# A change to a kernel

A Trainium2 kernel in raw Bass. Each change is traced through the code before it is run; then its result is given, and at the end why.

## The inputs

From the reference program:

~~~python
D_MODEL = 1024
BATCH = 1
SEQ = 256
DEPTH = 2
N_META = 16
HEAD_DIM = 64
A_Q_HEADS = D_MODEL // HEAD_DIM
A_KV_HEADS = A_Q_HEADS // 4
IDX_HEADS = 8
IDX_DIM = 64
B_HEADS = D_MODEL // HEAD_DIM
D_FF = 4 * D_MODEL
BLOCK = 128
TOPK_MAX = 256
ROPE_THETA = 10000.0
EPS = 1e-6
N_A = DEPTH // 2
N_B = DEPTH - N_A
A_Q_W = A_Q_HEADS * HEAD_DIM
A_KV_W = A_KV_HEADS * HEAD_DIM
IDX_Q_W = IDX_HEADS * IDX_DIM
A_SPLITS = (A_Q_W, A_Q_W + A_KV_W, A_Q_W + 2 * A_KV_W,
            A_Q_W + 2 * A_KV_W + IDX_Q_W, A_Q_W + 2 * A_KV_W + IDX_Q_W + IDX_DIM)
A_IN_W = A_SPLITS[-1] + IDX_HEADS
B_W = B_HEADS * HEAD_DIM
KV_IN_W = 2 * B_W + B_HEADS
N_MIXERS = 2
N_CONV_LAYERS = (DEPTH + N_MIXERS - 1) // N_MIXERS
N_ATTN_LAYERS = DEPTH // N_MIXERS
CONV_WIDTH = 3
ATT_HEADS = 8
ATT_HEAD_DIM = D_MODEL // (2 * ATT_HEADS)
Q_BLOCK = 128
PEER_HEADS = 8
PEER_KEYS = 128
PEER_N_EXPERTS = PEER_KEYS * PEER_KEYS
PEER_TOPK = 16
PEER_QK_DIM = 256
PEER_HALF = PEER_QK_DIM // 2
def setup_inputs(seed=0):
    out = dict(first_inputs(seed))
    for name, value in second_inputs(seed + 1).items():
        if name != "x":
            out[name + "_2"] = value
    return out
def setup_inputs(seed=0):
    import zlib
    import numpy as np
    out = dict(_drawn_inputs(seed))
    spreads = {}
    factors = {'a_q_gain': 8.0,
     'a_k_gain': 8.0,
     'kv_norm': 6.09,
     'kv_k_gain': 8.0,
     'b_q_gain': 8.0,
     'attn_subln_g_2': 23.29}
    for name, (base, spread) in spreads.items():
        noise = np.random.default_rng([zlib.crc32(name.encode()), seed]).standard_normal(out[name].shape)
        drawn = base * np.exp(spread * noise) if base else spread * noise
        out[name] = __import__('jax').numpy.asarray(drawn.astype(out[name].dtype))
    for name, factor in factors.items():
        out[name] = (out[name] * factor).astype(out[name].dtype)
    return out
~~~

## The kernel

This version passes the check below. Parts that the changes do not touch are left out, as marked.

~~~python
import math
from contextlib import ExitStack
import numpy as np
import concourse.bass as bass
from concourse import mybir
F32 = mybir.dt.float32
F32R = mybir.dt.float32r
U32 = mybir.dt.uint32
ALU = mybir.AluOpType
ACT = mybir.ActivationFunctionType
AX = mybir.AxisListType
P = 128
D = 1024
KC = D // P
SEQ = 256
N_META = 16
T = SEQ + N_META
FF = 4 * D
HD = 64
HEADS = 16
TILE_N = 512
# ... lines 22 to 25 left out
GONE = -3.0e38
TOPK = 64
# ... lines 28 to 35 left out
SLOTS = PEER_HEADS * PK
RING = 8
# ... lines 38 to 40 left out
ROWS = [(0, N_META), (N_META, P), (N_META + P, P)]
# ... lines 42 to 45 left out
G_F, G_BK, G_BV, G_BQ, G_BOUT = 23, 24, 26, 28, 30
# ... lines 47 to 50 left out
VEC = {}
def _vec_layout():
    at = 0
# ... lines 54 to 62 left out
    at = 0
# ... lines 64 to 69 left out
def build(nc, xT_in, w_stream, ada_w, tab_in, vec_in, alibi_in, subkeys, experts, lam_in, subln_in, out):
    ctx = ExitStack()
    with ctx:
        def sb(name, shape, dt=F32):
            return ctx.enter_context(nc.sbuf_tensor(name, shape, dt))
        def sem(name):
            return ctx.enter_context(nc.semaphore(name))
        def twin(name, shape, at):
            return nc.alloc_sbuf_tensor_at(name, shape, F32R, offset=at)
        at = -(-nc.sbuf_base // 32) * 32
# ... lines 80 to 83 left out
        at = -(-nc.sbuf_base // 32) * 32
        hT = sb("hT", [P, KC, T])
        hTl = twin("hTl", [P, KC, T], at)
        hTh = sb("hTh", [P, KC, T], F32R)
# ... lines 88 to 93 left out
        ident_r = sb("ident_r", [P, P], F32R)
        negsel_r = sb("negsel_r", [P, 16], F32R)
# ... lines 96 to 100 left out
        banks = [ctx.enter_context(nc.psum_tensor(f"bank{i}", [P, TILE_N], F32)) for i in range(8)]
        def carve(start):
            at = [start]
            def take(*shape, dt=F32):
                n = int(np.prod(shape))
                ap = arena[:, at[0]:at[0] + n]
                at[0] += n
                assert at[0] <= ARENA, at[0]
                if dt is U32:
                    ap = ap.bitcast(dt)
                if len(shape) == 1:
                    return ap
                names = "abcd"[:len(shape)]
                return ap.rearrange(f"p ({' '.join(names)}) -> p {' '.join(names)}",
                                    **{k: s for k, s in zip(names, shape)})
            take.at = at
            return take
# ... lines 118 to 125 left out
        ATT = first.at[0]
# ... lines 127 to 132 left out
        m = carve(ATT)
        qA = m(8, T)
        kA = m(2, T)
        vA = m(3, 256)
        wiA = m(16)
# ... lines 138 to 155 stand in the diff
        cth = arena_twin("cth", [P, T], m.at[0])
        m(T)
# ... lines 158 to 174 stand in the diff
        RINGN = RING * 2 * D
        g_ring = arena[:, 0:RINGN].rearrange("p (r n) -> p r n", r=RING)
        peer = carve(RINGN)
        pqT = peer(2, 2, SEQ)
        hrow = peer(2, D)
# ... lines 180 to 247 left out
        def vcol(name, i=0, n=1):
            at, _ = VEC[name]
            return vec[:, at + i:at + i + n]
        ident, ones = table("ident"), table("ones")
        causal = table("causal")
# ... lines 253 to 258 left out
        hn_hi, hn_split, kv_hi, kv_split = sem("hn_hi"), sem("hn_split"), sem("kv_hi"), sem("kv_split")
        ot_split, h1_hi, h1_split = sem("ot_split"), sem("h1_hi"), sem("h1_split")
        mod_hi, mod_split, zc_hi, zc_split = sem("mod_hi"), sem("mod_split"), sem("zc_hi"), sem("zc_split")
        lin_done = sem("lin_done")
        sq_ready, ss_ready, rt_ready, hn_ready = sem("sq_ready"), sem("ss_ready"), sem("rt_ready"), sem("hn_ready")
        res_done = sem("res_done")
        dve_seq, act_seq, pool_seq = sem("dve_seq"), sem("act_seq"), sem("pool_seq")
        ki_roped, wi_ready, qi_roped, v_ready = sem("ki_roped"), sem("wi_ready"), sem("qi_roped"), sem("v_ready")
        pair_sq, pair_ss, pair_rt, pair_done = sem("pair_sq"), sem("pair_ss"), sem("pair_rt"), sem("pair_done")
# ... lines 268 to 275 stand in the diff
        silu_done, ada_summed, ada_red, ada_ready = sem("silu_done"), sem("ada_summed"), sem("ada_red"), sem("ada_ready")
        mod_ready, xa_ready = sem("mod_ready"), sem("xa_ready")
        conv_copied, conv_z, conv_ready = sem("conv_copied"), sem("conv_z"), sem("conv_ready")
        xn_ready, mean_done, xc_done, sq2_done, var_done, rt2_done, ln_done = (
            sem("xn_ready"), sem("mean_done"), sem("xc_done"), sem("sq2_done"), sem("var_done"), sem("rt2_done"),
            sem("ln_done"))
        hrow_done, hrow_copied, pq_copied, sk_done, sc_copied = (
            sem("hrow_done"), sem("hrow_copied"), sem("pq_copied"), sem("sk_done"), sem("sc_copied"))
        ts_shift, ts_exp, idx_ready, gate_ready = sem("ts_shift"), sem("ts_exp"), sem("idx_ready"), sem("gate_ready")
        g_landed = [sem(f"g_landed{r}") for r in range(RING)]
        slot_used = [sem(f"slot_used{r}") for r in range(RING)]
        dot_done, diag_ready, f_copied, ft_done = (
            sem("dot_done"), sem("diag_ready"), sem("f_copied"), sem("ft_done"))
        d_qk, d_v, d_s, d_smd, d_nm, d_exp, d_ad, d_ptd, d_ptc, d_pvd, d_oc, d_sqd, d_ssd, d_rtd, d_on = (
            sem("d_qk"), sem("d_v"), sem("d_s"), sem("d_smd"), sem("d_nm"), sem("d_exp"), sem("d_ad"), sem("d_ptd"),
# ... lines 291 to 302 stand in the diff
        def _(sp):
            sp.dma_start(xT[:, :, :], xT_in).then_inc(x_landed, 16)
# ... lines 305 to 316 left out
        def _(pool):
# ... lines 318 to 377 left out
        def _(pe):
# ... lines 379 to 387 left out
            def chunk(g, c, dst, rhs, ready=None):
                pe.wait_ge(lo_done, CPT * g + c + 1)
                for kc in range(KC):
                    if ready:
                        ready(kc)
                    last = mm3(dst, wparts(g, kc, c * P, (c + 1) * P), rhs(kc), kc == 0, kc == KC - 1)
                last.then_inc(lin_done, 1)
            def rows(g, c0, n, dst, lhs, inc):
                pe.wait_ge(lo_done, CPT * g + -(-(c0 + n) // P))
                for kc in range(KC):
                    last = mm3(dst, lhs(kc), wparts(g, kc, c0, c0 + n), kc == 0, kc == KC - 1)
                if inc:
                    last.then_inc(lin_done, inc)
            def after(sem_, n):
                return lambda kc: pe.wait_ge(sem_, n + kc + 1)
            def norm_sums(i, n0):
                if i:
                    pe.wait_ge(ada_ready, i)
                for kc in range(KC):
                    pe.wait_ge(sq_ready, 8 * i + kc + 1)
# ... lines 408 to 477 stand in the diff
                        if g > g0:
                            pe.wait_ge(res_done, done0 + c + 1)
                        chunk(g, c, banks[c][:, 0:n], rhs)
            def mlp(layer, n0):
                n = T - n0
                g0 = G_W1[layer]
                rhs = parts(hTh, hTl, n0, T)
                def up(p, s, wait):
                    for c in range(CPT):
# ... lines 487 to 489 left out
                        for kc in range(KC):
                            if not wait and c == 0:
                                pe.wait_ge(hn_split, 8 * (1, 3)[layer] + kc + 1)
                            last = mm3(banks[c][:, 0:n], wparts(g0 + s, kc, c * P, (c + 1) * P), rhs(kc), kc == 0,
# ... lines 494 to 551 left out
            for n in range(2 * IDX_HEADS):
                r, h = 1 + n // IDX_HEADS, n % IDX_HEADS
                q0, nq = ROWS[r]
# ... lines 555 to 558 left out
                bank = banks[4 + n % 4][:, 0:w]
# ... lines 560 to 562 left out
            for n in range(4):
# ... lines 564 to 566 left out
                elif n == 1:
                    pe.wait_ge(v_ready, 3)
                elif n == 3:
# ... lines 570 to 572 left out
                    pair_sums(n)
                chunk(g, c + 1, banks[b + 1][:, 0:T], h_all)
# ... lines 575 to 581 stand in the diff
            mlp(0, 0)
            ada_reduce(1)
# ... lines 584 to 586 left out
            for kc in range(KC):
                pe.wait_ge(kv_split, kc + 1)
                last = mm3(banks[0][0:16, 0:T], wparts(G_F, kc, 0, 16), kv_all(kc), kc == 0, kc == KC - 1)
            last.then_inc(lin_done, CPT)
# ... lines 591 to 609 left out
            for x in range(2):
                g = G_BV + x
                for half in range(2):
                    c0 = half * TILE_N // 2
                    for r, (q0, nq) in enumerate(ROWS):
                        if x and half == 0:
                            pe.wait_ge(v_ready, 3 + r + 1)
                        rows(g, c0, TILE_N // 2, banks[r][0:nq, c0:c0 + TILE_N // 2], parts(kvh, kvl, q0, q0 + nq),
                             ((0, 0, 2), (1, 0, 1))[half][r])
            pe.wait_ge(v_ready, 9)
            pe.wait_ge(hn_split, 24)
            normed_chunks(G_BQ, 8, SEQ, parts(hTh, hTl, N_META, T))
            pe.wait_ge(pair_done, 5 + 16)
# ... lines 623 to 629 stand in the diff
            mlp(1, N_META)
            ada_reduce(3)
            def layer_norm(i):
                if i == 0:
                    pe.wait_ge(ada_ready, 4)
                for kc in range(KC):
                    pe.wait_ge(xn_ready, (0, 16, 24, 40)[i] + kc + 1)
                    last = mm(banks[4][:, 0:SEQ], table("ones_mean"), xnT[:, kc], start=kc == 0, stop=kc == KC - 1)
                last.then_inc(mean_done, 1)
                for kc in range(KC):
                    pe.wait_ge(sq2_done, 8 * i + kc + 1)
                    last = mm(banks[5][:, 0:SEQ], table("ones_mean"), sq2T[:, kc], start=kc == 0, stop=kc == KC - 1)
                last.then_inc(var_done, 1)
            def peer_layer(layer):
                def slot(s):
                    t, r = s // SLOTS, s % RING
                    pe.wait_ge(diag_ready, 2 * SLOTS * layer + s + 1)
                    for b in range(2):
                        last = mm(banks[2 * t + b][:, :], diag[:, r], g_ring[:, r, D + b * TILE_N:D + (b + 1) * TILE_N],
# ... lines 649 to 743 left out
            def d_turn(n):
# ... lines 745 to 748 left out
                for kt in range(r + 1):
                    last = nc.tensor.transpose(banks[6 + n % 2][:, kt * P:(kt + 1) * P], d_a[:, n % 2, kt * P:(kt + 1) * P],
                                               ident)
                last.then_inc(d_ptd, 1)
            def d_values(n):
# ... lines 754 to 757 left out
                for kt in range(r + 1):
                    last = mm(banks[h // 4][:, (h % 4) * P:(h % 4 + 1) * P], d_at[:, n % 2, kt * P:(kt + 1) * P],
                              dv[:, kt, h * P:(h + 1) * P], start=kt == 0, stop=kt == r)
                last.then_inc(d_pvd, 1)
            N = len(items_d)
            for n in range(N + 3):
                if n < N:
                    d_scores(n)
                if 2 <= n < N + 2:
                    d_turn(n - 2)
                if n >= 3:
                    d_values(n - 3)
# ... lines 770 to 782 stand in the diff
                        pe.wait_ge(xn_ready, 24 + c + 1)
                    chunk(G_WO + x, c, banks[c][:, 0:SEQ], h2)
# ... lines 785 to 788 left out
        def _(act):
            af = nc.scalar.activation
            seq = [0]
            def link(ins):
                seq[0] += 1
                ins.then_inc(act_seq, 1)
                act.wait_ge(act_seq, seq[0])
# ... lines 796 to 808 left out
            def norm_squares(i, n0, chunks):
                for kc in chunks:
                    if i:
                        act.wait_ge(res_done, 8 * (i - 1) + kc + 1)
                    af(sqT[:, kc, n0:T], xT[:, kc, n0:T], ACT.Square).then_inc(sq_ready, 1)
# ... lines 814 to 818 left out
            def norm_root(i, n0):
                af(warm[:, :], vcol("eps", 0), ACT.Sqrt)
# ... lines 821 to 848 stand in the diff
                    act.wait_ge(h1_done, p * (2 * CPT) + (32 * layer + m + 1))
                    at = bass.ds(p * (2 * CPT) + m, 1)
                    nc.scalar.copy(h1h[:, at, 0:n], h1T[:, at, 0:n]).then_inc(h1_hi, 1)
# ... lines 852 to 891 left out
            def pair_root(n, w, scale, eps):
# ... lines 893 to 895 left out
                af(rt[:, n % 2, 0:w], banks[4 + (n % 2 if n < 5 else (n - 5) % 2)][:, 0:w], ACT.Sqrt, scale=scale,
                   bias=vcol("eps", eps)).then_inc(pair_rt, 1)
# ... lines 898 to 900 left out
            for r, (q0, nq) in enumerate(ROWS):
                act.wait_ge(lin_done, CPT * G_KV + (3, 4, 4)[r])
                src = banks[2][0:nq, 0:256] if r == 0 else banks[3][:, 256 * (r - 1):256 * r]
# ... lines 904 to 907 left out
            for n in range(2 * IDX_HEADS):
# ... lines 909 to 912 left out
                af(reluA[:, n % 2, 0:w], banks[4 + n % 4][:, 0:w], ACT.Relu).then_inc(logit_relu, 1)
            for n in range(1, 5):
                g, c = G_Q + (n - 1) // 2, 2 * ((n - 1) % 2)
                if n >= 2:
                    pair_root(n - 1, T, 1.0 / HD, 0)
                pair_squares(n, g, c, Q_BANK[n - 1])
                split_hi(g + 1, c)
# ... lines 920 to 926 stand in the diff
            hi_parts(hTh, hT, 0, T, hn_ready, hn_hi, 8)
# ... lines 928 to 931 left out
            hi_parts(hTh, hT, 0, T, hn_ready, hn_hi, 24)
# ... lines 933 to 951 left out
            for x in range(2):
                split_hi(G_BV + x + 1, 0, 2)
                split_hi(G_BV + x + 1, 1, 2)
                for r, (q0, nq) in enumerate(ROWS):
# ... lines 956 to 958 left out
                        split_hi(G_BV + x + 1, 3, CPT)
# ... lines 960 to 966 stand in the diff
            hi_parts(hTh, hT, N_META, T, hn_ready, hn_hi, 32)
# ... lines 968 to 970 left out
            def layer_norm(i):
                for kc in range(KC):
                    act.wait_ge(xc_done, 8 * i + kc + 1)
                    af(sq2T[:, kc], xnT[:, kc], ACT.Square).then_inc(sq2_done, 1)
# ... lines 975 to 1071 left out
            for n in range(N + 2):
                if n < N:
                    r, h = items_d[n]
                    w = (r + 1) * P
                    for p in range(2):
# ... lines 1077 to 1080 left out
                        af(d_p[:, k % 4, 0:w], d_sm[:, k % 4, 0:w], ACT.Exp, bias=d_nmx[:, k:k + 1],
                           accum_out=d_sum[:, k:k + 1]).then_inc(d_exp, 1)
                if n >= 2:
# ... lines 1084 to 1090 left out
                    if h == A_HEADS - 1:
                        act.wait_ge(d_pvd, x + 1)
                        for b in range(2):
                            nc.scalar.copy(d_o[:, r, b * TILE_N:(b + 1) * TILE_N], banks[b][:, :]).then_inc(d_oc, 1)
            for r in range(2):
                act.wait_ge(d_oc, 2 * r + 2)
                af(d_o2[:, r], d_o[:, r], ACT.Square).then_inc(d_sqd, 1)
            for r in range(2):
                act.wait_ge(d_ssd, r + 1)
# ... lines 1100 to 1106 stand in the diff
            split_his(G_WO + 2)
            layer_norm(2)
# ... lines 1109 to 1112 left out
        def _(dve):
            v = nc.vector
            seq = [0]
            def link(ins):
                seq[0] += 1
                ins.then_inc(dve_seq, 1)
                dve.wait_ge(dve_seq, seq[0])
            def mark(ins):
                seq[0] += 1
                ins.then_inc(dve_seq, 1)
            def settle():
                dve.wait_ge(dve_seq, seq[0])
            def split_lo(g, c, p=0):
                dve.wait_ge(hi_done, p * (2 * CPT) + (CPT * g + c + 1))
                cols = slice(c * P, (c + 1) * P)
# ... lines 1128 to 1132 left out
            def lo_part(dst, src, hi, hi_sem, n, done):
                dve.wait_ge(hi_sem, n)
                v.tensor_tensor(dst, src, hi.bitcast(F32), ALU.subtract).then_inc(done, 1)
# ... lines 1136 to 1146 left out
            def turned_lo(n, q0, nq, b):
                src = banks[6 + b][:, :].rearrange("p (c q) -> p c q", c=4)[:, :, 0:nq]
                piece = slice(4 * b, 4 * b + 4)
                lo_part(hTl[:, piece, q0:q0 + nq], src, hTh[:, piece, q0:q0 + nq], ot_copied, n + 1, ot_split)
            def rope(a, b, out_a, out_b, done):
# ... lines 1152 to 1158 left out
                v.tensor_tensor(out_b, rope_t[:, 2], rope_t[:, 3], ALU.add).then_inc(done, 1)
            def residual(g0, n0, last_of_tile):
                for x in range(2):
                    for g in range(g0 + x * last_of_tile, g0 + (x + 1) * last_of_tile - 1):
                        split_los(g + 1)
                    for c in range(CPT):
                        g = g0 + x * last_of_tile + last_of_tile - 1
                        dve.wait_ge(lin_done, CPT * g + c + 1)
# ... lines 1167 to 1232 stand in the diff
                    return h1T[:, bass.ds(p * (2 * CPT) + m, 1), 0:n].rearrange("p a n -> p (a n)")
                def hidden_lo(p, m):
                    at = bass.ds(p * (2 * CPT) + m, 1)
                    flat = lambda a: a[:, at, 0:n].rearrange("p a n -> p (a n)")
                    lo_part(flat(h1l), hidden(p, m), flat(h1h), h1_hi, p * (2 * CPT) + (32 * layer + m + 1), h1_split)
                def two(p, s, before):
# ... lines 1239 to 1283 left out
            for n in range(2 * IDX_HEADS):
# ... lines 1285 to 1289 left out
                before = scoreA[:, r - 1, 0:w] if h else causal[:, T - w:T]
                v.scalar_tensor_tensor(scoreA[:, r - 1, 0:w], reluA[:, n % 2, 0:w], wiA[:, 8 * (r - 1) + h:8 * (r - 1) + h + 1],
                                       before, ALU.mult, ALU.add).then_inc(logit_used, 1)
            dve.wait_ge(logit_used, 2 * IDX_HEADS)
            for n in range(1, 5):
                if n < 3:
                    split_lo(4, 2 * n - 2)
# ... lines 1297 to 1307 stand in the diff
            squares(0, T)
            residual(G_W2[0], 0, 4)
            ada_add(1)
            norm_scale(2, 0, [(kvT, kvh, kvl, "kv_norm", 0, kv_hi, kv_split, 0), (hT, hTh, hTl, "attn_norm", 8, hn_hi, hn_split, 16)])
            split_los(G_BK)
            dve.wait_ge(fz_done, 1)
            link(v.tensor_scalar(fz[0:16, 3], fz[0:16, 0], 0.0, None, ALU.min))
# ... lines 1315 to 1319 left out
            def chunk_norms(g0, n0, w, gain, dst):
                for x in range(8):
# ... lines 1322 to 1325 left out
                    link(v.reciprocal(rinv[:, 1, 0:w], rt[:, n % 2, 0:w]))
                    v.scalar_tensor_tensor(dst[:, x], banks[x % CPT][:, 0:w], vcol(gain), rinv[:, 1, 0:w], ALU.mult,
                                           ALU.mult).then_inc(pair_done, 1)
            chunk_norms(G_BK, 0, T, "gain_bk", kB)
            split_los(G_BV + 1)
# ... lines 1331 to 1338 stand in the diff
            squares(1, SEQ)
            residual(G_W2[1], N_META, 4)
            dve.wait_ge(ada_ready, 3)
            def modulate_chunk(i, dst, c):
                v.tensor_scalar(dst[:, c, 0:SEQ], x2[:, c], adaM[:, i, 8 + c:9 + c], adaM[:, i, c:c + 1], ALU.mult,
                                ALU.add).then_inc(mod_ready, 1)
            def modulate_lo(i, dst, c):
                lo_part(hTl[:, c, 0:SEQ], dst[:, c, 0:SEQ], hTh[:, c, 0:SEQ], mod_hi, 8 * i + c + 1, mod_split)
            def layer_norm(i, dst=None):
# ... lines 1348 to 1354 left out
                scaled = []
# ... lines 1356 to 1558 left out
            for r in range(2):
                dve.wait_ge(d_sqd, r + 1)
                v.tensor_reduce(d_ss[:, r], heads(d_o2[:, r]), AX.X, ALU.add).then_inc(d_ssd, 1)
            for r in range(2):
                dve.wait_ge(d_rtd, r + 1)
                link(v.reciprocal(d_ri[:, r], d_rt[:, r]))
                link(v.tensor_tensor(heads(d_o[:, r]), heads(d_o[:, r]),
                                     d_ri[:, r].unsqueeze(2).to_broadcast([P, A_HEADS, P]), ALU.mult))
# ... lines 1567 to 1573 stand in the diff
            layer_norm(3)
def _chunked(a):
    a = np.asarray(a).reshape(-1, KC, P)
    return a.transpose(2, 0, 1).reshape(P, -1)
def _tiles(w):
    k, n = w.shape
    w = w.reshape(k // D, KC, P, n // TILE_N, TILE_N)
    return w.transpose(3, 0, 2, 1, 4).reshape(-1, P, KC, TILE_N)
def _constants():
    tab = np.zeros((P, N_TAB), np.float32)
    def put(name, a):
        at, n = TAB[name]
        tab[:a.shape[0], at:at + n] = a
    part = np.arange(P)
# ... lines 1588 to 1592 left out
    inv = np.float32(1.0) / (np.float32(10000.0) ** (np.arange(0, HD, 2, dtype=np.float32) / np.float32(HD)))
# ... lines 1594 to 1634 left out
        at, n = VEC[name]
# ... lines 1636 to 1641 left out
    for name, src in (("gain_q", "a_q_gain"), ("gain_k", "a_k_gain")):
# ... lines 1643 to 1672 left out
~~~

## The check

Each version is built for the chip and then run in the instruction-level simulator with its race detector on. The run must end, and the outputs must be finite and agree with the reference within bounds. A version can fail by a data race, a semaphore race, a deadlock, NaN or inf, wrong values, a read of memory that it has not written, or a refusal by the build. The simulator fills memory that was never written with NaN and refuses most reads of bytes that still belong to an earlier tile.

## Change 1, to the kernel above

~~~diff
--- before.py
+++ after.py
@@ -138,18 +138,21 @@
         maskA = m(2, T)
         top8 = m(8)
         scoreA = m(2, T)
-        att_oA = carve(m.at[0])(3, D)
+        after_mask = m.at[0]
         qiA = m(4, T)
         kiA = m(2, T)
         reluA = m(2, T)
         rope_t = m(4, T)
         pairn = m(2, T)
         sq_pair = m(2, 2, T)
+        m = carve(after_mask)
+        ptA = [m(1, HEADS, N_META), m(2, HEADS, P), m(3, HEADS, P)]
+        smA, pA = m(2, 4, T), m(2, 4, T)
         m = carve(ATT)
-        att_oB = carve(ATT)(3, D)
         kvl = arena_twin("kvl", [P, KC, T], m.at[0])
         kvT = m(KC, T)
-        m = carve(ATT + 3 * D)
+        m = carve(ATT)
+        smB, pB = m(2, 4, T), m(2, 4, T)
         kB = m(8, T)
         qB = m(8, SEQ)
         cT = m(T)
@@ -158,17 +161,11 @@
         ctl = arena_twin("ctl", [P, T], m.at[0])
         m(T)
         vB = m(3, D)
-        att_o = [att_oA, att_oB]
-        m = carve(m.at[0])
-        att_sm = m(4, T)
-        att_p = m(4, T)
-        att_pt = m(2, 3 * P)
-        att_mx = m(3, 16)
-        att_nmx = m(3, 16)
-        att_sum = m(3, 16)
-        att_rs = m(3, 16)
+        ptB = m(2, 3, 4, P)
         kvh = arena_twin("kvh", [P, KC, T], m.at[0])
         m(KC, T)
+        att_sm, att_p = [smA, smB], [pA, pB]
+        att_mx, att_nmx, att_sum, att_rs = m(2, 4), m(2, 4), m(2, 4), m(2, 4)
         m = carve(FIRST)
         sq_k = m(2, T)
         fz = m(4, T)
@@ -268,8 +265,9 @@
         logit_done, logit_relu, logit_used = sem("logit_done"), sem("logit_relu"), sem("logit_used")
         ident_ready = sem("ident_ready")
         s_done, sm_done, nmx_done, exp_done = sem("s_done"), sem("sm_done"), sem("nmx_done"), sem("exp_done")
-        pt_done, pt_copied, pv_done = sem("pt_done"), sem("pt_copied"), sem("pv_done")
-        o_copied, ot_done, ot_copied = sem("o_copied"), sem("ot_done"), sem("ot_copied")
+        p_scaled, pt_done, pt_copied, pt_copied2, pv_done = (
+            sem("p_scaled"), sem("pt_done"), sem("pt_copied"), sem("pt_copied2"), sem("pv_done"))
+        ot_done, ot_copied = sem("ot_done"), sem("ot_copied")
         relu_done, h1_done = sem("relu_done"), sem("h1_done")
         fz_done, fln_done, c_ready = sem("fz_done"), sem("fln_done"), sem("c_ready")
         ada_landed = [sem(f"ada_landed{s}") for s in range(2)]
@@ -291,12 +289,21 @@
             sem("d_ptc"), sem("d_pvd"), sem("d_oc"), sem("d_sqd"), sem("d_ssd"), sem("d_rtd"), sem("d_on"))
         lam_sum, lam_exp = sem("lam_sum"), sem("lam_exp")
         out_done = sem("out_done")
-        items_a = [(r, i) for r in range(3) for i in range(HEADS)]
-        items_b = [(r, i) for r in (1, 2) for i in range(HEADS)]
-        items_all = [(0, n, r, i) for n, (r, i) in enumerate(items_a)] + [(1, n, r, i) for n, (r, i) in enumerate(items_b)]
+        quads = [[(r, x) for r in range(3) for x in range(4)], [(r, x) for r in (1, 2) for x in range(4)]]
+        N_QUADS = [len(q) for q in quads]
+        def before(layer, n, count):
+            return sum(count(r) for r, x in (quads[0] + quads[1])[:n + N_QUADS[0] * layer])
+        def quad_no(layer, n):
+            return n + N_QUADS[0] * layer
+        def turns(layer, n):
+            return before(layer, n, lambda r: r + 1)
+        def copies(layer, n):
+            return before(layer, n, lambda r: min(r + 1, 2))
+        def copies2(layer, n):
+            return before(layer, n, lambda r: int(r == 2))
+        def outs(layer, n):
+            return n if layer == 0 else 3 * 4 + n
         items_d = [(r, h) for r in range(2) for h in range(A_HEADS)]
-        def head_of(layer, i):
-            return (i % 4) * 4 + i // 4 if layer == 0 else i
         Q_BANK = (0, 2, 6, 0)
         block = ctx.enter_context(nc.Block())
         @block.sync
@@ -408,70 +415,95 @@
                     last = mm(banks[4][:, 0:T - n0], ones[:, 0:P], sqT[:, kc, n0:T], start=kc == 0, stop=kc == KC - 1)
                 last.then_inc(ss_ready, 1)
             def attention(layer):
-                items = items_a if layer == 0 else items_b
-                base = 0 if layer == 0 else len(items_a)
-                tiles0 = 0 if layer == 0 else 3
+                N = N_QUADS[layer]
                 def scores(n):
-                    r, i = items[n]
+                    r, x = quads[layer][n]
                     q0, nq = ROWS[r]
                     w = q0 + nq
-                    if n >= 4 or layer:
-                        pe.wait_ge(sm_done, base + n - 3)
-                    bank = banks[2 + n % 4][0:nq, 0:w]
+                    at = quad_no(layer, n)
                     if layer == 0:
-                        j, g = i // 4, slice(32 * (i % 4), 32 * (i % 4) + 32)
-                        mm(bank, qA[g, 2 * j, q0:w], kA[g, 0, 0:w], start=True, stop=False)
-                        mm(bank, qA[g, 2 * j + 1, q0:w], kA[g, 1, 0:w], start=False, stop=True).then_inc(s_done, 1)
+                        for half in range(2):
+                            for b in range(4):
+                                if n and half == 0:
+                                    pe.wait_ge(sm_done, 4 * (at - 1) + b + 1)
+                                g = slice(32 * b, 32 * b + 32)
+                                last = mm(banks[b][0:nq, 0:w], qA[g, 2 * x + half, q0:w], kA[g, half, 0:w], start=half == 0,
+                                          stop=half == 1)
+                                if half:
+                                    last.then_inc(s_done, 1)
                     else:
-                        g = slice(64 * (i % 2), 64 * (i % 2) + 64)
-                        mm(bank, qB[g, i // 2, q0 - N_META:w - N_META], kB[g, i // 2, 0:w], start=True, stop=False)
-                        for part in (cth, ctl):
-                            mm(bank, part[0:16, q0:w], ident_r[0:16, i:i + 1].to_broadcast([16, w]), start=False, stop=False)
-                            last = mm(bank, negsel_r[0:16, i:i + 1].to_broadcast([16, nq]), part[0:16, 0:w], start=False,
-                                      stop=part is ctl)
-                        last.then_inc(s_done, 1)
+                        for b in range(4):
+                            if n:
+                                pe.wait_ge(sm_done, 4 * (at - 1) + b + 1)
+                            g = slice(64 * (b % 2), 64 * (b % 2) + 64)
+                            mm(banks[b][0:nq, 0:w], qB[g, 2 * x + b // 2, q0 - N_META:w - N_META], kB[g, 2 * x + b // 2, 0:w],
+                               start=True, stop=False)
+                        for b in range(4):
+                            h = 4 * x + b
+                            for part in (cth, ctl):
+                                last = mm(banks[b][0:nq, 0:w], negsel_r[0:16, h:h + 1].to_broadcast([16, nq]), part[0:16, 0:w],
+                                          start=False, stop=part is ctl)
+                            last.then_inc(s_done, 1)
                 def turn(n):
-                    r, i = items[n]
+                    r, x = quads[layer][n]
                     q0, nq = ROWS[r]
-                    pe.wait_ge(exp_done, base + n + 1)
-                    if n >= 2 or layer:
-                        pe.wait_ge(pt_copied, base + n - 1)
+                    at = quad_no(layer, n)
+                    pe.wait_ge(p_scaled, 4 * at + 4)
                     for kt in range(r + 1):
                         k0, nk = ROWS[kt]
-                        last = nc.tensor.transpose(banks[6 + n % 2][0:nk, kt * P:kt * P + nq],
-                                                   att_p[0:nq, n % 4, k0:k0 + nk], ident[0:nq, 0:nq])
-                    last.then_inc(pt_done, 1)
-                def values(n):
-                    r, i = items[n]
-                    q0, nq = ROWS[r]
-                    pe.wait_ge(pt_copied, base + n + 1)
-                    if i == 0 and (r != items[0][0] or layer):
-                        pe.wait_ge(o_copied, tiles0 + r - items[0][0])
-                    h = head_of(layer, i)
-                    for kt in range(r + 1):
-                        nk = ROWS[kt][1]
-                        v = vA[0:nk, kt, (h // 4) * HD:(h // 4 + 1) * HD] if layer == 0 else vB[0:nk, kt, h * HD:(h + 1) * HD]
-                        last = mm(banks[h // 8][0:nq, (h % 8) * HD:(h % 8 + 1) * HD], att_pt[0:nk, n % 2, kt * P:kt * P + nq],
-                                  v, start=kt == 0, stop=kt == r)
+                        if n and kt < 2:
+                            pe.wait_ge(pt_copied, copies(layer, n - 1) + min(kt + 1, copies(layer, n) - copies(layer, n - 1)))
+                        elif n and copies2(layer, n):
+                            pe.wait_ge(pt_copied2, copies2(layer, n))
+                        for b in range(4):
+                            last = nc.tensor.transpose(banks[4 + kt][0:nk, b * P:b * P + nq],
+                                                       att_p[layer][0:nq, n % 2, b, k0:k0 + nk], ident[0:nq, 0:nq])
+                        last.then_inc(pt_done, 1)
+                def copied(n):
+                    pe.wait_ge(pt_copied, copies(layer, n + 1))
+                    if copies2(layer, n + 1):
+                        pe.wait_ge(pt_copied2, copies2(layer, n + 1))
+                def open_half(unit):
+                    if unit % N_OUTS >= 2 or unit >= 3 * 4:
+                        pe.wait_ge(ot_split, unit - 1)
+                N_OUTS = 3 * 4
+                def values_a(r):
+                    nq = ROWS[r][1]
+                    for g in range(4):
+                        unit = 4 * r + g
+                        open_half(unit)
+                        for par in range(2):
+                            for kt in range(r + 1):
+                                nk = ROWS[kt][1]
+                                rhs = ptA[r].rearrange("p k (g h a) q -> p k g a h q", g=4, h=2)[0:nk, kt, g, par, :, 0:nq]
+                                dst = banks[7][64 * par:64 * par + 64, :].rearrange("p (u h q) -> p u h q", u=2, h=2)
+                                last = mm(dst[:, g % 2, :, 0:nq], vA[0:nk, kt, g * HD:(g + 1) * HD], rhs, start=kt == 0,
+                                          stop=kt == r)
+                        last.then_inc(pv_done, 1)
+                def values_b(n):
+                    r, x = quads[1][n]
+                    nq = ROWS[r][1]
+                    unit = outs(1, n)
+                    open_half(unit)
+                    for b in range(4):
+                        h = 4 * x + b
+                        for kt in range(r + 1):
+                            nk = ROWS[kt][1]
+                            at = (n % 2) * 256 + (b // 2) * P
+                            last = mm(banks[7][64 * (b % 2):64 * (b % 2) + 64, at:at + nq], vB[0:nk, kt, h * HD:(h + 1) * HD],
+                                      ptB[0:nk, n % 2, kt, b, 0:nq], start=kt == 0, stop=kt == r)
                     last.then_inc(pv_done, 1)
-                N = len(items)
-                for n in range(N + 3):
+                for n in range(N + 2):
                     if n < N:
                         scores(n)
-                    if 2 <= n < N + 2:
-                        turn(n - 2)
-                    if n >= 3:
-                        values(n - 3)
-                for x, r in enumerate(range(items[0][0], 3)):
-                    q0, nq = ROWS[r]
-                    pe.wait_ge(o_copied, tiles0 + x + 1)
-                    if x:
-                        pe.wait_ge(ot_split, 2 * (tiles0 + x))
-                    for c in range(KC):
-                        last = nc.tensor.transpose(banks[6 + c // 4][:, (c % 4) * P:(c % 4) * P + nq],
-                                                   att_o[layer][0:nq, r, c * P:(c + 1) * P], ident[0:nq, 0:nq])
-                        if c % 4 == 3:
-                            last.then_inc(ot_done, 1)
+                    if 1 <= n < N + 1:
+                        turn(n - 1)
+                    if n >= 2:
+                        copied(n - 2)
+                        if layer:
+                            values_b(n - 2)
+                        elif quads[0][n - 2][1] == 3:
+                            values_a(quads[0][n - 2][0])
             def out_proj(g0, n, rhs, done0):
                 for g in (g0, g0 + 1):
                     for c in range(CPT):
@@ -575,7 +607,7 @@
             pair_sums(4)
             pe.wait_ge(pair_done, 5)
             attention(0)
-            pe.wait_ge(ot_split, 6)
+            pe.wait_ge(ot_split, 12)
             out_proj(G_AOUT, T, h_all, 0)
             ada_reduce(0)
             norm_sums(1, 0)
@@ -623,7 +655,7 @@
             pe.wait_ge(c_ready, 1)
             pe.wait_ge(ident_ready, 2)
             attention(1)
-            pe.wait_ge(ot_split, 10)
+            pe.wait_ge(ot_split, 20)
             out_proj(G_BOUT, SEQ, parts(hTh, hTl, N_META, T), 16)
             ada_reduce(2)
             norm_sums(3, N_META)
@@ -770,13 +802,13 @@
             for r in range(2):
                 pe.wait_ge(d_on, r + 1)
                 if r:
-                    pe.wait_ge(ot_split, 12)
+                    pe.wait_ge(ot_split, 22)
                 for c in range(KC):
                     last = nc.tensor.transpose(banks[6 + c // 4][:, (c % 4) * P:(c % 4 + 1) * P],
                                                d_o2[:, r, c * P:(c + 1) * P], ident)
                     if c % 4 == 3:
                         last.then_inc(ot_done, 1)
-            pe.wait_ge(ot_split, 14)
+            pe.wait_ge(ot_split, 24)
             for x in range(2):
                 for c in range(CPT):
                     if x:
@@ -821,28 +853,45 @@
                 act.wait_ge(ss_ready, i + 1)
                 af(rt[:, 0, 0:T - n0], banks[4][:, 0:T - n0], ACT.Sqrt, scale=1.0 / D,
                    bias=vcol("eps", 0)).then_inc(rt_ready, 1)
-            def copy_turned(layer):
-                n = 0 if layer == 0 else 6
-                for r in ((0, 1, 2) if layer == 0 else (1, 2)):
+            def attention(layer):
+                N = N_QUADS[layer]
+                def out_hi(n):
+                    r, x = quads[layer][n]
                     q0, nq = ROWS[r]
-                    for b in range(2):
-                        act.wait_ge(ot_done, n + 1)
-                        src = banks[6 + b][:, :].rearrange("p (c q) -> p c q", c=4)[:, :, 0:nq]
-                        nc.scalar.copy(hTh[:, 4 * b:4 * b + 4, q0:q0 + nq], src).then_inc(ot_copied, 1)
-                        n += 1
-            def attention(layer):
-                items = items_a if layer == 0 else items_b
-                base = 0 if layer == 0 else len(items_a)
-                for n in range(len(items)):
-                    if n < len(items):
-                        r, i = items[n]
+                    if layer == 0:
+                        units = [(4 * r + g, g) for g in range(4)] if x == 3 else []
+                    else:
+                        units = [(outs(1, n), x)]
+                    for unit, g in units:
+                        act.wait_ge(pv_done, unit + 1)
+                        src = banks[7][:, :].rearrange("p (u h q) -> p u h q", u=2, h=2)[:, unit % 2, :, 0:nq]
+                        nc.scalar.copy(hTh[:, 2 * g:2 * g + 2, q0:q0 + nq], src).then_inc(ot_copied, 1)
+                for n in range(N + 2):
+                    if n < N:
+                        r, x = quads[layer][n]
                         q0, nq = ROWS[r]
                         w = q0 + nq
-                        act.wait_ge(nmx_done, base + n + 1)
-                        if n >= 4:
-                            act.wait_ge(pt_done, base + n - 3)
-                        af(att_p[0:nq, n % 4, 0:w], att_sm[0:nq, n % 4, 0:w], ACT.Exp, scale=HD ** -0.5 if layer == 0 else 1.0,
-                           bias=att_nmx[0:nq, r, i:i + 1], accum_out=att_sum[0:nq, r, i:i + 1]).then_inc(exp_done, 1)
+                        act.wait_ge(nmx_done, quad_no(layer, n) + 1)
+                        if n >= 2:
+                            act.wait_ge(pt_done, turns(layer, n - 1))
+                        for b in range(4):
+                            af(att_p[layer][0:nq, n % 2, b, 0:w], att_sm[layer][0:nq, n % 2, b, 0:w], ACT.Exp,
+                               scale=HD ** -0.5 if layer == 0 else 1.0, bias=att_nmx[0:nq, n % 2, b:b + 1],
+                               accum_out=att_sum[0:nq, n % 2, b:b + 1]).then_inc(exp_done, 1)
+                    if 1 <= n < N + 1:
+                        r, x = quads[layer][n - 1]
+                        nq = ROWS[r][1]
+                        if layer and n >= 3:
+                            act.wait_ge(pv_done, outs(1, n - 3) + 1)
+                        for kt in range(min(r + 1, 2)):
+                            nk = ROWS[kt][1]
+                            act.wait_ge(pt_done, turns(layer, n - 1) + kt + 1)
+                            src = banks[4 + kt][0:nk, :].rearrange("p (b q) -> p b q", b=4)[:, :, 0:nq]
+                            dst = (ptB[0:nk, (n - 1) % 2, kt, :, 0:nq] if layer else
+                                   ptA[r].rearrange("p k (g j) q -> p k g j q", g=4)[0:nk, kt, :, x, 0:nq])
+                            nc.scalar.copy(dst, src).then_inc(pt_copied, 1)
+                    if n >= 2:
+                        out_hi(n - 2)
             def relus(layer, n):
                 g0 = G_W1[layer]
                 def hidden_hi(p, m):
@@ -920,7 +969,6 @@
                 split_hi(g + 1, c + 1)
             pair_root(4, T, 1.0 / HD, 0)
             attention(0)
-            copy_turned(0)
             split_his(G_AOUT + 1)
             last_tile(G_AOUT + 1, 1, 0)
             norm_root(1, 0)
@@ -960,7 +1008,6 @@
                     nc.scalar.copy(vB[0:nq, r, x * TILE_N:(x + 1) * TILE_N], banks[r][0:nq, :]).then_inc(v_ready, 1)
             chunk_roots(G_BQ, 8, SEQ, 1.0, 1)
             attention(1)
-            copy_turned(1)
             split_his(G_BOUT + 1)
             last_tile(G_BOUT + 1, 3, N_META)
             norm_root(3, N_META)
@@ -1100,7 +1147,7 @@
                 af(d_rt[:, r], d_ss[:, r], ACT.Sqrt, scale=1.0 / P, bias=vcol("eps", 2)).then_inc(d_rtd, 1)
             for r in range(2):
                 for b in range(2):
-                    act.wait_ge(ot_done, 10 + 2 * r + b + 1)
+                    act.wait_ge(ot_done, 2 * r + b + 1)
                     src = banks[6 + b][:, :].rearrange("p (c q) -> p c q", c=4)
                     nc.scalar.copy(hTh[:, 4 * b:4 * b + 4, r * P:(r + 1) * P], src).then_inc(ot_copied, 1)
             split_his(G_WO + 1)
@@ -1167,66 +1214,81 @@
                         k = CPT * x + c
                         v.tensor_tensor(xT[:, k, n0:T], banks[c][:, 0:T - n0], xT[:, k, n0:T], ALU.add).then_inc(res_done, 1)
                         split_lo(g + 1, c)
-            def select_keys(r):
+            def select_round(r):
                 w = sum(ROWS[r])
                 s = scoreA[:, r - 1, 0:w]
-                for _ in range(TOPK // 8):
-                    link(v.max(top8, s))
-                    link(v.match_replace(s, top8, s, GONE))
+                link(v.max(top8, s))
+                link(v.match_replace(s, top8, s, GONE))
+            def keys_selected(r):
+                w = sum(ROWS[r])
+                s = scoreA[:, r - 1, 0:w]
                 link(v.tensor_scalar(maskA[:, r - 1, 0:w], s, GONE / 2, NEG, ALU.is_gt, ALU.mult))
                 link(v.tensor_tensor(maskA[:, r - 1, 0:w], maskA[:, r - 1, 0:w], causal[:, T - w:T], ALU.add))
             def attention(layer):
-                items = items_a if layer == 0 else items_b
-                base = 0 if layer == 0 else len(items_a)
-                for n in range(len(items) + 3):
-                    if layer == 0 and n == HEADS + 8:
-                        select_keys(2)
-                    if n < len(items):
-                        r, i = items[n]
-                        q0, nq = ROWS[r]
-                        w = q0 + nq
-                        dve.wait_ge(s_done, base + n + 1)
-                        if n >= 4:
-                            dve.wait_ge(exp_done, base + n - 3)
-                        bias = maskA[:, r - 1, 0:w] if layer == 0 and r else causal[0:nq, T - w if r else T - P:(T - P + N_META) if r == 0 else T]
-                        v.tensor_tensor_reduce(att_sm[0:nq, n % 4, 0:w], banks[2 + n % 4][0:nq, 0:w], bias, 1.0, -3.0e38,
-                                               ALU.add, ALU.max, att_mx[0:nq, r, i:i + 1]).then_inc(sm_done, 1)
-                        dve.wait_ge(sm_done, base + n + 1)
-                        v.tensor_scalar(att_nmx[0:nq, r, i:i + 1], att_mx[0:nq, r, i:i + 1],
-                                        -(HD ** -0.5) if layer == 0 else -1.0, None, ALU.mult).then_inc(nmx_done, 1)
-                    if 2 <= n < len(items) + 2:
-                        x = n - 2
-                        r, i = items[x]
-                        nq = ROWS[r][1]
-                        dve.wait_ge(pt_done, base + x + 1)
-                        if x >= 2 or layer:
-                            dve.wait_ge(pv_done, base + x - 1)
-                        nk = P if r else N_META
-                        cols = r * P + nq
-                        v.tensor_copy(att_pt[0:nk, x % 2, 0:cols], banks[6 + x % 2][0:nk, 0:cols]).then_inc(pt_copied, 1)
-                    if n >= 3:
-                        x = n - 3
-                        r, i = items[x]
-                        nq = ROWS[r][1]
-                        if i == HEADS - 1:
-                            dve.wait_ge(pv_done, base + x + 1)
-                            link(v.reciprocal(att_rs[0:nq, r], att_sum[0:nq, r]))
-                            for b in range(2):
-                                inv = att_rs[0:nq, r]
-                                if layer == 0:
-                                    inv = inv.rearrange("p (j g) -> p g j", g=4)[:, 2 * b:2 * b + 2]
-                                    inv = inv.unsqueeze(3).to_broadcast([nq, 2, 4, HD])
-                                    dst = att_o[layer][0:nq, r, b * TILE_N:(b + 1) * TILE_N].rearrange("p (g j d) -> p g j d", g=2, j=4)
-                                    src = banks[b][0:nq, :].rearrange("p (g j d) -> p g j d", g=2, j=4)
-                                else:
-                                    inv = inv[:, 8 * b:8 * b + 8].unsqueeze(2).to_broadcast([nq, 8, HD])
-                                    dst = att_o[layer][0:nq, r, b * TILE_N:(b + 1) * TILE_N].rearrange("p (h d) -> p h d", h=8)
-                                    src = banks[b][0:nq, :].rearrange("p (h d) -> p h d", h=8)
-                                ins = v.tensor_tensor(dst, src, inv, ALU.mult)
-                                if b == 0:
-                                    mark(ins)
-                                else:
-                                    ins.then_inc(o_copied, 1)
+                N = N_QUADS[layer]
+                def masked(n):
+                    r, x = quads[layer][n]
+                    q0, nq = ROWS[r]
+                    w = q0 + nq
+                    at = quad_no(layer, n)
+                    if layer == 0 and r:
+                        bias = maskA[:, r - 1, 0:w]
+                    elif r:
+                        bias = causal[:, T - w:T]
+                    else:
+                        bias = causal[0:nq, T - P:(T - P + N_META)]
+                    for b in range(4):
+                        dve.wait_ge(s_done, 4 * at + b + 1)
+                        v.tensor_tensor_reduce(att_sm[layer][0:nq, n % 2, b, 0:w], banks[b][0:nq, 0:w], bias, 1.0, -3.0e38,
+                                               ALU.add, ALU.max, att_mx[0:nq, n % 2, b:b + 1]).then_inc(sm_done, 1)
+                    dve.wait_ge(sm_done, 4 * at + 4)
+                    v.tensor_scalar(att_nmx[0:nq, n % 2], att_mx[0:nq, n % 2],
+                                    -(HD ** -0.5) if layer == 0 else -1.0, None, ALU.mult).then_inc(nmx_done, 1)
+                def turned(n):
+                    r, x = quads[layer][n]
+                    nq = ROWS[r][1]
+                    if r < 2:
+                        return
+                    if layer and n >= 2:
+                        dve.wait_ge(pv_done, outs(1, n - 2) + 1)
+                    dve.wait_ge(pt_done, turns(layer, n) + 3)
+                    src = banks[6][:, :].rearrange("p (b q) -> p b q", b=4)
+                    dst = ptB[:, n % 2, 2] if layer else ptA[2].rearrange("p k (g j) q -> p k g j q", g=4)[:, 2, :, x]
+                    v.tensor_copy(dst, src).then_inc(pt_copied2, 1)
+                def scaled(n):
+                    r, x = quads[layer][n]
+                    q0, nq = ROWS[r]
+                    w = q0 + nq
+                    dve.wait_ge(exp_done, 4 * quad_no(layer, n) + 4)
+                    link(v.reciprocal(att_rs[0:nq, n % 2], att_sum[0:nq, n % 2]))
+                    for b in range(4):
+                        p = att_p[layer][0:nq, n % 2, b, 0:w]
+                        v.tensor_scalar(p, p, att_rs[0:nq, n % 2, b:b + 1], None, ALU.mult).then_inc(p_scaled, 1)
+                def out_lo(n):
+                    r, x = quads[layer][n]
+                    q0, nq = ROWS[r]
+                    if layer == 0:
+                        units = [(4 * r + g, g) for g in range(4)] if x == 3 else []
+                    else:
+                        units = [(outs(1, n), x)]
+                    for unit, g in units:
+                        src = banks[7][:, :].rearrange("p (u h q) -> p u h q", u=2, h=2)[:, unit % 2, :, 0:nq]
+                        lo_part(hTl[:, 2 * g:2 * g + 2, q0:q0 + nq], src, hTh[:, 2 * g:2 * g + 2, q0:q0 + nq], ot_copied,
+                                unit + 1, ot_split)
+                for n in range(N + 2):
+                    if n < N:
+                        masked(n)
+                    if n >= 2:
+                        turned(n - 2)
+                    if 1 <= n < N + 1:
+                        scaled(n - 1)
+                    if n >= 2:
+                        out_lo(n - 2)
+                    if layer == 0 and n < 7:
+                        select_round(2)
+                        if n == 6:
+                            select_round(2)
+                            keys_selected(2)
             def squares(layer, n):
                 g0 = G_W1[layer]
                 def hidden(p, m):
@@ -1297,11 +1359,11 @@
                     split_lo(4, 2 * n - 1)
                 pair_norm(n, Q_BANK[n - 1], "gain_q", qA[:, 2 * n - 2], qA[:, 2 * n - 1])
                 if n == 2:
-                    select_keys(1)
+                    for _ in range(TOPK // 8):
+                        select_round(1)
+                    keys_selected(1)
             split_los(5)
             attention(0)
-            for n in range(6):
-                turned_lo(n, *ROWS[n // 2], n % 2)
             residual(G_AOUT, 0, 1)
             ada_add(0)
             norm_scale(1, 0, [(hT, hTh, hTl, "mlp_norm", 0, hn_hi, hn_split, 8)])
@@ -1331,8 +1393,6 @@
             split_los(G_BV + 2)
             chunk_norms(G_BQ, 8, SEQ, "gain_bq", qB)
             attention(1)
-            for n in range(4):
-                turned_lo(6 + n, *ROWS[1 + n // 2], n % 2)
             residual(G_BOUT, N_META, 1)
             ada_add(2)
             norm_scale(3, N_META, [(hT, hTh, hTl, "mlp_norm", 8, hn_hi, hn_split, 24)])
@@ -1567,7 +1627,7 @@
                 v.tensor_tensor(heads(d_o2[:, r]), heads(d_o[:, r]),
                                 sublns.unsqueeze(1).to_broadcast([P, A_HEADS, P]), ALU.mult).then_inc(d_on, 1)
             for n in range(4):
-                turned_lo(10 + n, n // 2 * P, P, n % 2)
+                turned_lo(20 + n, n // 2 * P, P, n % 2)
             mixer_residual(2, G_WO)
             layer_norm(2, hf)
             peer_layer(1)
~~~

### Trace

1. Hunks in order.
   - Layout: `att_oA`, `att_oB` and `att_pt` go. `ptA`, `smA`, `pA` are carved after `scoreA`; `smB`, `pB`, `ptB` join the second layout; the `(2, 4)` statistics are carved after `kvh`.
   - Semaphores: `p_scaled`, `pt_copied2` added, `o_copied` removed; quad counters added.
   - PE: scores in banks 0-3, transposes in 4-6, outputs in halves of bank 7. `ot_split` constants become 12, 20, 22, 24.
   - ACT: exps per quad, copies of turned tiles, `out_hi`; `copy_turned` removed. `ot_done` base 10 becomes 0.
   - DVE: `select_round`, `masked`, `turned`, `scaled`, `out_lo`; the `turned_lo` loops removed, the last one based at 20.

2. Counters. `before` slices `(quads[0] + quads[1])` at `n + 12*layer`.
   - At layer 0, n=4 (r=1), kt=0 waits `pt_copied >= copies(3) + 1 = 4`; kt=1 waits 3 + min(2, 1) = 4, correct because quad 3 has one copy.
   - At n=9, kt=2 waits `pt_copied2 >= copies2(9) = 1`, which is quad 8's DVE copy. At n=8, bank 6 was last read before `pair_done` 5.
   - ACT at n waits `pt_done >= turns(n-1)`, which is all transposes through quad n-2, so slot n%2 of `att_p` is free.
   - `ot_split` has 12 units in layer 0, 8 in layer 1 and 4 for the differential part, giving 20, 22 and 24. `ot_done` now counts only the last part, so base 0 agrees.

3. Deadlock? In iteration n PE issues scores(n), turn(n-1), then values for n-2. turn(n-1) needs `p_scaled` from DVE's `scaled(n-1)`, which follows masked(n) and turned(n-2) in DVE order. masked(n) needs scores(n), already issued; turned(n-2) needs turn(n-2), issued the trip before. ACT's copies of quad n-1 follow exp(n), which needs masked(n). `out_lo(n-2)` needs only the values of n-2 and ACT's `out_hi(n-2)`. For four units in a row, `open_half` at unit 2 waits `ot_split` 1, which unit 0 supplies. No cycle appears.

4. Scores. Layer 0 keeps two accumulating matmuls per bank, K=32, one bank per row tile. Layer 1 drops the `ident_r` term. That term adds the query's own cumulative value to every column of a row, so a softmax over the row cancels it, and the max is taken on the same shifted row. Closed for values.

5. Key selection. Rounds run at n=0..5 once each and twice at n=6, which makes 8 = `TOPK // 8`. `keys_selected(2)` at n=6 precedes masked(8), the first reader of row 1 of `maskA`. Closed.

6. Layout A in fp32 words from ATT: qA 8·272 = 2176; kA 544 → 2720; vA 768 → 3488; wiA 16 → 3504; maskA → 4048; top8 → 4056; scoreA → 4600 = `after_mask`. Then ptA[0] 256 → 4856; ptA[1] 2·16·128 = 4096 → 8952; ptA[2] 6144 → 15096; smA 2176 → 17272; pA 2176 → 19448. `ARENA` itself is left out, so its limit cannot be formed here.

7. Layout B, again from ATT: smB and pB → 4352; kB → 6528; qB 2048 → 8576; cT → 8848; cth → 9120; ctl → 9392; vB 3072 → 12464; ptB 2·3·4·128 = 3072 → 15536; kvh → 17712. Then `att_mx` is 17712-17720, `att_nmx` 17720-17728, `att_sum` 17728-17736, `att_rs` 17736-17744.

8. Do these statistics, used by layer 0 too, meet pA? pA spans 17272-19448. Slot 0, b=1 covers 17544-17816, so the four arrays are `pA[:, 0, 1, 168:200]`. For r=0 w=16 and for r=1 w=144, so neither reaches column 168. For r=2 w=272, so quads 8 and 10 (slot 0) do reach it.

9. Quad 8, ACT: `af(att_p[layer][0:nq, n % 2, b, 0:w], ...)` with b=1 writes columns 0-272 of that row, over all four arrays. The b=2 exp then takes `bias=att_nmx[0:nq, 0, 2:3]`, now a probability. The exp is thus computed with a wrong bias, and `scaled(8)` reads overwritten sums.

10. Is that write ordered against DVE? After masked(8), DVE goes to turned(6), scaled(7), out_lo(6), then masked(9), which writes `att_mx[0:nq, 1, b]` and `att_nmx[0:nq, 1]`. Its wait is `s_done >= 37` and up, met by scores(9), which waits only `sm_done` of quad 8. Nothing in masked(9) waits for `exp_done` of quad 8. ACT's exp(8) waits `nmx_done >= 9` and `pt_done`, neither tied to masked(9). Both writes hit the same words, unordered: a data race. scaled(7) also touches `att_rs[:, 1]` beside it with no order against exp(8).

11. Bank 7. `open_half(unit)` waits for unit-2 only, and the two halves are columns of one bank on the same partitions. In `values_a(0)`, unit 0 raises `pv_done` to 1 and PE goes straight to unit 1 while ACT's `nc.scalar.copy` reads unit 0 from bank 7. ACT likewise may read unit 1 while DVE's `lo_part` reads unit 0. The Trainium skill's PSUM page says two engines on one bank and quadrant at once raise a collision even at disjoint columns, reads included. The columns themselves are disjoint, and `start=True` clears bits only after the preceding group has finished, so sums are safe; the simultaneous access is not ordered.

12. Remaining places. In layer 1, kvT and kvl lie under smB, but PE waits `v_ready` 9 before attention. ptB slots wait `pv_done` of n-2 on both copiers. Each operand engine is legal: PSUM is touched only by PE, ACT and DVE.

13. Weighing. The overlap of `att_mx`..`att_rs` with pA is fixed by arithmetic and holds on every schedule; it gives unordered ACT and DVE writes at quads 8 and 9. The bank 7 sharing stands earlier, at r=0. Wrong values, possibly an overflowed exp, would follow, but the race detector should meet the unordered accesses first. The forecast is a data race.

Verdict before the run: it fails with a data race (chance of passing: 3 in 100).

### Result

The version failed with a data race.

~~~text
PsumBankConflict: PSUM bank conflict (core 0): Activation READ(bank7) and the earlier PE WRITE(bank7) both use PSUM bank 7, partitions 0-31, and nothing orders them: the earlier instruction is PE instruction #629 and engine Activation is only synchronized with PE instructions through #628.
Prior Instruction I-3310 :  PE Matmult out=[dt.float32@bank7_set+256:[[512, 64], [128, 2], [1, 16]]] in=[dt.float32@arena_set+12984:[[28672, 16], [32, 2], [1, 16]], dt.float32@arena_set+11104:[[28672, 16], [1, 64]]] start_tensor_calc=True stop_tensor_calc=True tile_size=(32, 64) tile_position=(0, 0) 
Current Instruction I-12538 : ACT TensorCopy wait:S[pv_done]>=1 out=[dt.float32r@hTh_set:[[2176, 128], [272, 2], [1, 16]]] in=[dt.float32@bank7_set:[[512, 128], [128, 2], [1, 16]]]  update:S[ot_copied]++1
~~~

## Trying a fix

Step 11: #629 (I-3310, `bank7_set+256`) opens unit 1, while Activation's I-12538, released by `pv_done` 1, reads unit 0. `open_half` must await the preceding unit's `ot_split`; disjoint halves cannot replace this. Steps 8 to 10 name a second fault: `att_mx` through `att_rs` must leave `pA`.

~~~diff
--- before.py
+++ after.py
@@ -149,4 +149,5 @@
         ptA = [m(1, HEADS, N_META), m(2, HEADS, P), m(3, HEADS, P)]
         smA, pA = m(2, 4, T), m(2, 4, T)
+        att_mx, att_nmx, att_sum, att_rs = m(2, 4), m(2, 4), m(2, 4), m(2, 4)
         m = carve(ATT)
         kvl = arena_twin("kvl", [P, KC, T], m.at[0])
@@ -166,5 +167,4 @@
         m(KC, T)
         att_sm, att_p = [smA, smB], [pA, pB]
-        att_mx, att_nmx, att_sum, att_rs = m(2, 4), m(2, 4), m(2, 4), m(2, 4)
         m = carve(FIRST)
         sq_k = m(2, T)
@@ -465,7 +465,6 @@
                         pe.wait_ge(pt_copied2, copies2(layer, n + 1))
                 def open_half(unit):
-                    if unit % N_OUTS >= 2 or unit >= 3 * 4:
-                        pe.wait_ge(ot_split, unit - 1)
-                N_OUTS = 3 * 4
+                    if unit:
+                        pe.wait_ge(ot_split, unit)
                 def values_a(r):
                     nq = ROWS[r][1]
~~~

Each bank 7 unit now follows DVE's read of the preceding one, itself after Activation's read. Layer 0's waits need only DVE and ACT work whose scores and transposes PE already issued, so no cycle appears. Statistics occupy ATT+19448 to 19480, beyond both layouts. The message gives ATT as 11104-2720=8384, so they end at 27864, inside the 28672-word row. Left-out arena users and another hidden ordering fault remain the risks; a pass is likelier. Chance of passing: 80 in 100.

The patched version passed the check.

The run confirms the two edits together on the simulator, though not on a chip; the statistics' move was not run alone. The patch cures the bank 7 fault. It gives up the overlap of filling one half while the other drains, and keeps the quad scheme. The forecast's ATT is 64 words too high: the message shows unit 1, so 11104 is the start of `vA[0:nk, kt, g * HD:(g + 1) * HD]` at g = 1. ATT is 11104-2720-64 = 8320, and the statistics end at 27800, still inside the 28672-word row.

## Why change 1 failed

The Trainium skill's PSUM page decides the case: engines collide by bank and quadrant, not by column. Before the change, outputs went to banks 0 and 1, and `pe.wait_ge(o_copied, ...)` held their reuse. Later transposes into banks 6 and 7 waited for the preceding row tile's `ot_split`.

For the statistics the rule is that names alive together need separate words. One shared carve used to place them after `att_p` and `att_pt`.

A chip can be harmed where the two accesses coincide: the PSUM page measured `PSUM_COLLISION` and wrong read data even for disjoint columns.

The trace in hindsight. The forecast was right. Step 11 names the reported fault, although step 13 leads with the statistics.

The second fault, steps 8 to 10, stands on recount: layout B ends at 17712, pA row b=1 starts at 17544, so the statistics sit at columns 168 to 200, and only r=2 (w=272) reaches them. Neither `s_done >= 37` nor `exp_done` of quad 7 orders `masked(9)` against exp(8). The failing run stopped before this, so no run shows its effect. The patched version removes it by carving the statistics right after `smA, pA`, 19448 words from ATT, past the end of layout B. Step 6's `ARENA` limit rested on left-out lines; the build did reach the simulator, and the patched version, 32 words longer, passed.

To carry over. When a change splits one PSUM bank into column halves as a double buffer, check that each engine's access to one half is ordered, one way or the other, against every other engine's access to the other half on the same quadrants, two reads included, because conflicts count by bank and quadrant.
